# A change to a kernel

A Trainium2 kernel in raw Bass. Each change is traced through the code before it is run; then its result is given, and at the end why.

## The inputs

From the reference program:

~~~python
D_MODEL = 1024
BATCH = 1
SEQ = 256
DEPTH = 2
BLOCK = 128
EPS = 1e-6
NEG = -1e30
MLA_HEADS = 8
MLA_Q_RANK = 256
MLA_KV_RANK = 128
MLA_NOPE = 64
MLA_ROPE = 32
MLA_V = 64
MLA_WIDTH = MLA_HEADS * MLA_V
ROPE_THETA = 10000.0
SWA_HEADS = 8
SWA_KV_HEADS = 2
SWA_GROUP = SWA_HEADS // SWA_KV_HEADS
SWA_HEAD_DIM = 64
SWA_WINDOW = 128
SWA_WIDTH = SWA_HEADS * SWA_HEAD_DIM
SWA_KV_WIDTH = SWA_KV_HEADS * SWA_HEAD_DIM
DIFF_HEADS = 4
DIFF_HEAD_DIM = 64
DIFF_WIDTH = DIFF_HEADS * 2 * DIFF_HEAD_DIM
REL_BUCKETS = 32
REL_MAX_DIST = 128
REL_HEADS = SWA_HEADS + DIFF_HEADS
N_BRANCH = 3
IN_SPLITS = (MLA_Q_RANK, MLA_KV_RANK, MLA_ROPE, MLA_WIDTH,
             SWA_WIDTH, SWA_KV_WIDTH, SWA_KV_WIDTH, SWA_WIDTH,
             DIFF_WIDTH, DIFF_WIDTH, DIFF_WIDTH, DIFF_WIDTH,
             N_BRANCH * D_MODEL)
IN_COLS = sum(IN_SPLITS)
N_EVEN = (DEPTH + 1) // 2
N_ODD = DEPTH // 2
LRU_WIDTH = D_MODEL // 2
LRU_BLOCKS = 8
LRU_BLOCK = LRU_WIDTH // LRU_BLOCKS
TOP_K = 2
def setup_inputs(seed=0):
    out = dict(first_inputs(seed))
    for name, value in second_inputs(seed + 1).items():
        if name != "x":
            out[name + "_2"] = value
    return out
def setup_inputs(seed=0):
    import zlib
    import numpy as np
    out = dict(_drawn_inputs(seed))
    spreads = {}
    factors = {'g_q': 4.65,
     'sink': 8.0,
     'norm_mix_2': 2.936,
     'norm_ffn_2': 2.77,
     'norm_final_2': 8.11,
     'ev_ga_b_2': 8.0,
     'ev_gx_b_2': 8.0,
     'ev_f_b_2': 15.131,
     'od_gate_b_2': 5.156,
     'od_head_norm_2': 4.667}
    for name, (base, spread) in spreads.items():
        noise = np.random.default_rng([zlib.crc32(name.encode()), seed]).standard_normal(out[name].shape)
        drawn = base * np.exp(spread * noise) if base else spread * noise
        out[name] = __import__('jax').numpy.asarray(drawn.astype(out[name].dtype))
    for name, factor in factors.items():
        out[name] = (out[name] * factor).astype(out[name].dtype)
    return out
~~~

## The kernel

This version passes the check below. Parts that the changes do not touch are left out, as marked.

~~~python
from contextlib import ExitStack
import numpy as np
import concourse.bass as bass
from concourse import mybir
F32 = mybir.dt.float32
F32R = mybir.dt.float32r
I32 = mybir.dt.int32
U32 = mybir.dt.uint32
ALU = mybir.AluOpType
ACT = mybir.ActivationFunctionType
AX_X = mybir.AxisListType.X
P = 128
EPS = 1e-6
NEG = -1e30
HEAD = 64
# ... lines 16 to 18 left out
def shape_constants(S):
# ... lines 20 to 41 left out
    chunkmask = ((i // 64 == j // 64) & (j <= i))
# ... lines 43 to 47 left out
    before = (j < i)
    flip = np.eye(P)[::-1]
    iota = np.tile(np.arange(P)[None, :], (P, 1))
    out = dict(ident=np.eye(P), onehot=onehot, window=window, cos=cos, sin=sin, rot=rot, causal=causal,
               chunkmask=chunkmask, restart=restart, pick=pick, before=before,
# ... lines 53 to 57 left out
    def tick(self, sem, *step, by=1):
        self.counts[sem.name] = self.counts.get(sem.name, 0) + by
        self.counts[(sem.name, *step)] = self.counts[sem.name]
        return by
    def when(self, sem, *step):
        return self.known.get((sem.name, *step), 1)
def two_blocks(nc, A, C, out, known):
    _, S, D = A["x"].shape
    L = A["w_in"].shape[0]
    KD, NT = D // P, S // P
    FF = A["ev_ffn_w1_2"].shape[2]
    NE, _, FE = A["od_exp_w1_2"].shape[1:]
    SLOT, RING = 2176, 6
    ticks = Ticks(known)
    tick, when = ticks.tick, ticks.when
# ... lines 73 to 77 left out
    def split(t, *shape):
        if len(shape) == 2:
            return t.rearrange("p (a b) -> p a b", b=shape[1])
        if len(shape) == 3:
            return t.rearrange("p (a b c) -> p a b c", b=shape[1], c=shape[2])
        return t
# ... lines 84 to 87 left out
    BLK = 512
    EHALF, ERING = KD * BLK // 2, 14
    POOL = EHALF * ERING
    PIECE, PIECES = KD * P, 4
# ... lines 92 to 99 left out
    def place(*shape):
        n = int(np.prod(shape))
        t = pool[:, taken[0]:taken[0] + n]
        taken[0] += n
        assert taken[0] <= POOL, taken[0]
        return split(t, *shape)
    expert_ring = pool
    ident = sb("ident", P)
# ... lines 108 to 113 left out
    sq_flat = sb("sq", KD * S, within=dense)
    probs = split(sq_flat, 4, NT, S)
    sq = split(sq_flat, KD, S)
# ... lines 117 to 134 left out
    before, iota = mean[256], mean[128]
# ... lines 136 to 154 left out
    vc = place(NT, 512)
    window_sb = vc[0:12, 0]
    subsq = qn
    ada_sum, ada_product = place(2, S), place(KD, S)
    rot, cos, sin = place(P), place(S), place(S)
    taken[0] = 0
    mask = place(P)
    clog = place(S)
    conv = place(4, S + 3)
    xc, yr = place(4, S), place(4, S)
    qf, kf = place(2, 4, S), place(2, 4, S)
    vf = place(NT, 512)
    rg, ig, ag, ug = place(4, S), place(4, S), place(4, S), place(4, S)
    mixed = place(4, S)
    lru_w = place(2, 4, P)
    flogw = rg.rearrange("p a b -> p (a b)").rearrange("p (k n) -> p k n", k=KD)
    taken[0] = 0
    gq, gk, glog = place(4, S), place(4, S), place(4, S)
# ... lines 173 to 180 stand in the diff
    decay = place(4, 4)
    ERING_FIRST = 8
    assert taken[0] <= (ERING_FIRST - 2) * EHALF
    taken[0] = (ERING_FIRST - 2) * EHALF
    gz, go = place(8, S), place(8, S)
    assert taken[0] <= ERING_FIRST * EHALF
    taken[0] = 0
    hidden = place(4, S)
    silu = place(4, S)
    bank = [ctx.enter_context(nc.psum_tensor(f"bank{i}", [P, 512], F32))[:, :] for i in range(8)]
    vec_at, rows = {}, []
    def vector_rows(name, ap, n, dst):
        vec_at[name] = (len(rows) and rows[-1][3] or 0)
        rows.append((dst, ap, n, vec_at[name] + n))
# ... lines 195 to 197 left out
    NA = rows[-1][3]
    for name in ("g_q", "g_kv", "g_sub", "ev_conv_b_2", "ev_ga_b_2", "ev_gx_b_2", "ev_lambda_2", "od_gate_b_2",
# ... lines 200 to 203 left out
    def vec(name, i, n=1):
        a = vec_at[name] + i
        return vecs[:, a:a + n]
# ... lines 207 to 230 left out
    loaded_gla, loaded_moe = sem("loaded_gla"), sem("loaded_moe")
# ... lines 232 to 235 left out
    psum_ready = sem("psum_ready")
    act_step, dve_step = sem("act_step"), sem("dve_step")
    x_ready, h_ready, sq_ready, rstd_ready = sem("x_ready"), sem("h_ready"), sem("sq_ready"), sem("rstd_ready")
# ... lines 239 to 244 left out
    proj_ready = sem("proj_ready")
    tanh_ready = sem("tanh_ready")
    z_ready, cn_ready, rope_ready = sem("z_ready"), sem("cn_ready"), sem("rope_ready")
# ... lines 248 to 253 left out
    gla_act, gla_dve, gstate_ready = sem("gla_act"), sem("gla_dve"), sem("gstate_ready")
    gscore_ready, go_ready = sem("gscore_ready"), sem("go_ready")
# ... lines 256 to 265 left out
    def item(key, src, shape=None, copies=None):
# ... lines 267 to 270 left out
        at = (n % RING) * SLOT
# ... lines 272 to 281 left out
    for l in range(L):
# ... lines 283 to 290 left out
        for key, a, b in edges:
            if key == "qb":
                for i in range(2):
                    src = cols("w_in", l, a, b)
# ... lines 295 to 298 left out
            elif key == "ckv":
                src = cols("w_in", l, a, b)
# ... lines 301 to 328 left out
    for n, key in enumerate(EVEN_IN):
# ... lines 330 to 332 left out
    NF = FF // 256
    for i in range(NF + 1):
        if i < NF:
            item(("f1", i), cols("ev_ffn_w1_2", 0, 256 * i, 256 * i + 256))
            item(("f3", i), cols("ev_ffn_w3_2", 0, 256 * i, 256 * i + 256))
        if i > 0:
# ... lines 339 to 345 stand in the diff
        item(("odout", i), cols("od_w_out_2", 0, 256 * i, 256 * i + 256))
    item(("router",), cols("od_router_2", 0, 0, NE))
    pieces = [((key,), j) for key in EVEN_IN for j in range(2)] + [(("evout", i), j) for i in range(4) for j in range(2)]
    for i in range(NF + 1):
        if i < NF:
            pieces += [((w, i), j) for j in range(2) for w in ("f1", "f3")]
# ... lines 352 to 354 left out
    piece_no = {pc: n for n, pc in enumerate(pieces)}
    piece_used = {}
    def piece_source(n):
        key, j = pieces[n]
        tile = stream[where[key]][0]
        return tile[:, j] if key[0] == "f2" else tile[:, :, P * j:P * j + P]
    def piece_tiles(n, *shape):
        return [split(t[:, n % PIECES], *shape) for t in (piece_hi, piece_lo)]
    written, freed_at = {}, {}
    def wrote(*key):
        tick(psum_ready, *key)
        return 1
    def psum(eng, *key):
        eng.wait_ge(psum_ready, when(psum_ready, *key))
        return bank[known.get(("bank", *key), 0)]
# ... lines 370 to 376 left out
    SCALE = {"a": float(HEAD + ROPE) ** -0.5, "b": HEAD ** -0.5, "c": HEAD ** -0.5, "f": HEAD ** -0.5}
# ... lines 378 to 381 left out
    CHUNKS = 4
# ... lines 383 to 407 left out
    def at(sem, i, *step, items=0):
# ... lines 409 to 412 left out
    def _(pe):
# ... lines 414 to 416 left out
        def claim(group, key, freed_by, *step):
            n = order[group][turn[group] % 4]
            turn[group] += 1
            if n in busy:
                pe.wait_ge(busy[n][0], busy[n][1])
            busy[n] = (freed_by, when(freed_by, *step))
            ticks.counts[("bank", *key)] = n
            return bank[n]
        def take(*key):
            n = where[key]
            pe.wait_ge(slot_loaded[n % RING], loaded_at[n])
            return stream[n][0]
        def release(*key):
            freed_at[where[key]] = (psum_ready, ticks.counts["psum_ready"])
        def chunk(key, group, freed_by, step, K, left, right, cols=S, rows=P, base=0, fresh=None):
            b = claim(group, key, freed_by, *step)
            for k in range(K):
                if fresh:
                    pe.wait_ge(h_ready, when(h_ready, *fresh, k))
                m = nc.tensor.matmul(b[base:base + rows, 0:cols], left(k), right(k), start=(k == 0), stop=(k == K - 1))
            m.then_inc(psum_ready, wrote(*key))
            return b
        def mean_square(key, n, scale, tile=sq, first=0):
            b = claim("gemm", ("ms", *key), rstd_ready, *key)
            for k in range(n):
                pe.wait_ge(sq_ready, when(sq_ready, *key, k))
                m = nc.tensor.matmul(b[:, 0:S], mean[scale], tile[:, first + k], start=(k == 0), stop=(k == n - 1))
            m.then_inc(psum_ready, wrote("ms", *key))
        def project(slot, key, n, freed_by, src=h, K=KD, first=0, fresh=None):
            for m in range(n):
                chunk((*key, first + m), "gemm", freed_by, (*key, first + m), K,
                      lambda k: slot[:, k, P * m:P * m + P], lambda k: src[:, k], fresh=fresh if m == 0 else None)
        def project_tokens(slot, key, width, freed_by, src=h, K=KD, a=0):
# ... lines 450 to 465 left out
        def project_piece(item_key, j, key, freed_by, fresh=None):
            w = take_piece(item_key, j, KD, P)
            b = claim("gemm", key, freed_by, *key)
            for k in range(KD):
                if fresh:
                    pe.wait_ge(left_ready, when(left_ready, *fresh, k))
                m = product(b[:, 0:S], [t[:, k] for t in w], (left_hi[:, k], left_lo[:, k]), k == 0, k == KD - 1)
            m.then_inc(psum_ready, wrote(*key))
            release_piece(item_key, j)
        def project_tokens_pieces(item_key, key, freed_by):
            for j in range(2):
                take_piece(item_key, j)
            n = piece_no[item_key, 0] % PIECES
            w = [t[:, n:n + 2].rearrange("p j (k n) -> p j k n", k=KD) for t in (piece_hi, piece_lo)]
            b = claim("gemm", key, freed_by, *key)
            for t in range(NT):
                for k in range(KD):
                    m = product(b[:, t * 256:t * 256 + 256],
                                [a[:, k, t * P:t * P + P] for a in (left_hi, left_lo)], [a[:, :, k] for a in w],
                                k == 0, k == KD - 1)
            m.then_inc(psum_ready, wrote(*key))
            for j in range(2):
                release_piece(item_key, j)
# ... lines 489 to 522 left out
        def scores(u):
# ... lines 524 to 533 left out
            for t in range(NT):
                s = b[:, S * t:S * t + S]
                r = slice(HEAD * (i % 2), HEAD * (i % 2) + HEAD)
                tok = slice(P * t, P * t + P)
# ... lines 538 to 557 left out
        def values(u):
# ... lines 559 to 561 left out
            at = {"a": HEAD * i, "b": HEAD * (i // 4), "c": P * (i // 2)}[br]
# ... lines 563 to 596 left out
        for l in range(L):
# ... lines 598 to 676 left out
            slot = [None]
# ... lines 678 to 706 left out
        chunk(("flog",), "gemm", clog_ready, ("flog",), KD, lambda k: flogw[:, k], lambda k: h[:, k],
              fresh=("mix", 0))
        def project_rows(name):
            for c in range(4):
                project_piece((name + "1" * (c // 2),), c % 2, (name, c), proj_ready,
                              fresh=("mix", 0) if (name, c) == ("xr", 0) else None)
# ... lines 713 to 762 left out
        pe.wait_ge(proj_ready, when(proj_ready, "kf", 3))
        pe.wait_ge(clog_rows, when(clog_rows, "all"))
# ... lines 765 to 782 left out
        def clear_sums():
            for n in range(4):
                if 4 + n in busy:
                    pe.wait_ge(*busy.pop(4 + n))
                nc.tensor.matmul(bank[4 + n], zeros_sb[:, 0:P], zeros_sb, start=True, stop=False,
                                 skip_group_check=True)
# ... lines 789 to 797 left out
        def up(i):
            for j in range(2):
                b = claim("gemm", ("up", i, j), hidden_ready, "ffn", i, j)
                for a, name in enumerate(("f1", "f3")):
# ... lines 802 to 807 left out
                    m.then_inc(psum_ready, wrote("up", i, j, a))
                    release_piece((name, i), j)
        up(0)
        for i in range(NF):
            if i + 1 < NF:
                up(i + 1)
            for j in range(2):
                pe.wait_ge(hidden_ready, when(hidden_ready, "parts", i, j))
                m = down(i, j, i == NF - 1 and j == 1)
                m.then_inc(psum_ready, wrote("down", i, j))
                release_piece(("f2", i), j)
# ... lines 819 to 878 stand in the diff
        b = claim("gemm", ("logits",), route_ready, "logits")
        for t in range(NT):
            for k in range(KD):
                if t == 0:
                    pe.wait_ge(h_ready, when(h_ready, "ffn", 1, k))
                m = nc.tensor.matmul(b[:, 8 * t:8 * t + 8], h[:, k, P * t:P * t + P], w[:, k], start=(k == 0),
                                     stop=(k == KD - 1))
        m.then_inc(psum_ready, wrote("logits"))
        release("router")
        for name, src, ready in (("h", h, None), ("x", x, None)):
            for t in range(NT):
                for g in range(2):
                    b = claim("attn", (name + "tok", t, g), tok_ready, name, t, g)
                    for c in range(4):
                        m = nc.tensor.transpose(b[:, P * c:P * c + P], src[:, 4 * g + c, P * t:P * t + P], ident)
                    m.then_inc(psum_ready, wrote(name + "tok", t, g))
        pe.wait_ge(loaded_moe, when(loaded_moe, "all"))
# ... lines 896 to 903 left out
        m.then_inc(psum_ready, wrote("pos"))
# ... lines 905 to 924 left out
        for g, m in gather():
            m.then_inc(psum_ready, wrote("gather", g))
# ... lines 927 to 929 left out
        m.then_inc(item_products, tick(item_products, by=max(span(item_products), 1)))
        ticks.counts[("item_products", "begin")] = ticks.counts["item_products"]
        count = pe.value_load(item_count[0:1, 0:1].bitcast(I32), min_val=NE, max_val=MAXI)
        with pe.Fori(0, count) as i:
            def weights(q, a):
                pe.wait_ge(item_vector, at(item_vector, i, "lo", q))
# ... lines 936 to 994 left out
    def _(act):
        def fetch(s, dst, src, **how):
            act.dma_start(dst, src, **how).then_inc(s, tick(s, by=16))
        for dst, ap, n, end in rows:
# ... lines 999 to 1015 left out
        for dst, name in ((rot, "rot"), (cos, "cos"), (sin, "sin")):
# ... lines 1017 to 1036 left out
        def squares(key, n, src, ready, behind=lambda k: None):
# ... lines 1038 to 1041 left out
        def piece_upper(n):
            if n >= len(pieces):
                return
            i = where[pieces[n][0]]
            act.wait_ge(slot_loaded[i % RING], loaded_at[i])
            if n >= PIECES:
                act.wait_ge(psum_ready, piece_used[n - PIECES])
            src = piece_source(n)
            nc.scalar.activation(piece_tiles(n, *src.shape[1:])[0], src, ACT.Copy)\
                .then_inc(piece_hi_ready, tick(piece_hi_ready, n))
# ... lines 1052 to 1054 left out
        def root(*key, slot=0):
            b = psum(act, "ms", *key)
            nc.scalar.activation(rstd[:, slot], b[:, 0:S], ACT.Sqrt, bias=eps)\
                .then_inc(root_ready, tick(root_ready, *key))
        def copy_out(key, dst, n=S):
            b = psum(act, *key)
            nc.scalar.activation(dst, b[0:dst.shape[0], 0:n], ACT.Copy).then_inc(proj_ready, tick(proj_ready, *key))
        def half_tanh(key, dst):
            b = psum(act, *key)
            nc.scalar.activation(dst, b[:, 0:S], ACT.Tanh, scale=0.5).then_inc(tanh_ready, tick(tanh_ready, *key))
        def exps(u):
# ... lines 1066 to 1068 left out
            src = bank[known.get(("bank", "s", br, l, i), 0)] if br == "a" else None
            for t in range(NT):
                s = src[:, S * t:S * t + S] if br == "a" else sbias[:, n % 2, t]
                m = nc.scalar.activation(probs[:, n % 4, t], s, ACT.Exp, bias=nmx[:, n % 4, t:t + 1],
                                         scale=SCALE["a"] if br == "a" else 1.0, accum_out=den[:, n % 4, t:t + 1])
# ... lines 1074 to 1195 left out
        def lru_gate(g, c):
            b = psum(act, "lru", g, c)
            nc.scalar.activation((rg, ig)[g][:, c], b[:, 0:S], ACT.Tanh, scale=0.5,
                                 bias=halfb[:, 4 * g + c:4 * g + c + 1]).then_inc(lru_act, tick(lru_act, "gate", g, c))
# ... lines 1200 to 1230 left out
        nc.scalar.activation(ug, ug, ACT.Sqrt, scale=-1.0).then_inc(lru_act, tick(lru_act, "root"))
        def fox_exps(i):
# ... lines 1233 to 1238 left out
            m.then_inc(exp_ready, tick(exp_ready, "exp", "f", i))
# ... lines 1240 to 1248 left out
        def fox_v(j):
            b = psum(act, "vf", j)
            nc.scalar.activation(vf[:, :, 256 * j:256 * j + 256], b.rearrange("p (t n) -> p t n", t=NT), ACT.Copy)\
                .then_inc(proj_ready, tick(proj_ready, "vf", j))
# ... lines 1253 to 1273 left out
        for p in range(UP, piece_no[("gq",), 0]):
# ... lines 1275 to 1282 left out
            piece_upper(p + PIECES)
        squares(("mix", 1), KD, x, lambda k: (x_ready, when(x_ready, "ffn", k)))
        root("mix", 1)
        for k in range(KD):
            left_upper(("mix", 1), k, h[:, k], h_ready, when(h_ready, "mix", 1, k))
        act.wait_ge(psum_ready, when(psum_ready, "ms", "mix", 1))
        fetch(loaded_gla, chunkmask, C["chunkmask"])
        fetch(loaded_gla, restart, C["restart"])
# ... lines 1291 to 1317 stand in the diff
                .then_inc(gla_act, tick(gla_act, "enb", hd))
            nc.scalar.activation(decay[:, hd], glog[:, hd, 63:256:64], ACT.Exp).then_inc(gla_act, tick(gla_act, "decay", hd))
            for n in range(CHUNKS):
# ... lines 1321 to 1341 stand in the diff
        fetch(loaded_moe, before, C["before"])
        fetch(loaded_moe, iota, C["iota"])
        ticks.counts[("loaded_moe", "all")] = ticks.counts["loaded_moe"]
        for name, dst in (("h", h_tok), ("x", acc)):
            for t in range(NT):
                for g in range(2):
                    b = psum(act, name + "tok", t, g)
                    nc.scalar.activation(dst[:, t, 512 * g:512 * g + 512], b, ACT.Copy)\
                        .then_inc(tok_ready, tick(tok_ready, name, t, g))
        act.wait_ge(route_ready, when(route_ready, "diff"))
        nc.scalar.activation(route[:, 8:10, 1:2], route[:, 8:10, 0:1], ACT.Exp).then_inc(route_act, tick(route_act, "exp"))
        act.dma_start(norm_row, A["norm_final_2"].partition_broadcast(P)).then_inc(loaded_norm, tick(loaded_norm, by=16))
        GB = (7, 2)
        for g in range(2):
            psum(act, "gather", g)
            m = nc.scalar.activation(xe_hi[:, 4 * g:4 * g + 4].rearrange("p a b -> p (a b)"), bank[GB[g]], ACT.Copy)
            if g == 0:
                m.then_inc(route_act, tick(route_act, "xe0"))
        m.then_inc(item_scalar, tick(item_scalar, by=max(span(item_scalar), 1)))
# ... lines 1361 to 1368 left out
        with act.Fori(0, count) as i:
            for q, (w, blk, half) in enumerate(halves):
                act.wait_ge(expert_loaded[q % ERING], i * (16 * NH // ERING) + 16 * (q // ERING + 1))
                act.wait_ge(item_products, at(item_products, i, "half", q - 3) if q >= 3 else
# ... lines 1373 to 1377 left out
                for step, n in after(q):
                    if step == "hid":
                        act.wait_ge(item_products, at(item_products, i, "half", nth[3, n, 1]))
                        nc.scalar.activation(hid, bank[2 * (n % 2)], ACT.Silu)\
                            .then_inc(item_scalar, tick(item_scalar, "silu", n))
                    elif step == "hT":
                        act.wait_ge(item_products, at(item_products, i, "turned", n))
                        nc.scalar.activation(hT_hi.rearrange("p a b -> p (a b)"), bank[6], ACT.Copy)\
                            .then_inc(item_scalar, tick(item_scalar, "hT", n))
                    elif step == "gateT":
                        act.wait_ge(item_products, at(item_products, i, "gateT"))
                        nc.scalar.activation(gateT, bank[7][:, 0:S], ACT.Copy)\
                            .then_inc(item_scalar, tick(item_scalar, "gateT"))
                    elif step == "xe":
                        for g in range(2):
                            act.wait_ge(item_products, at(item_products, i, "gather", g))
                            nc.scalar.activation(xe_hi[:, 4 * g:4 * g + 4].rearrange("p a b -> p (a b)"), bank[GB[g]],
                                                 ACT.Copy).then_inc(item_scalar, tick(item_scalar, "xe", g))
# ... lines 1396 to 1402 left out
        nc.scalar.activation(ssum, ssum, ACT.Sqrt, scale=1.0 / D, bias=eps).then_inc(last_scalar, tick(last_scalar, "root"))
    @block.vector
    def _(dve):
        V = nc.vector
        def link(m):
            m.then_inc(dve_step, tick(dve_step))
            dve.wait_ge(dve_step, ticks.counts["dve_step"])
# ... lines 1410 to 1422 left out
        V.tensor_copy(vecs[:, 0:NA + NB], b[:, 0:NA + NB]).then_inc(vecs_ready, tick(vecs_ready, "all"))
# ... lines 1424 to 1475 left out
        def gate(name, dst, *key):
            dve.wait_ge(tanh_ready, when(tanh_ready, name, *key))
            V.scalar_tensor_tensor(dst, dst, 1.0, bank_of(name, *key)[:, 0:S], ALU.add, ALU.mult)\
                .then_inc(z_ready, tick(z_ready, name, *key))
        def stats(u):
# ... lines 1481 to 1483 left out
            src = b.rearrange("p (t k) -> p t k", t=NT)
            if br != "a":
                for t in range(NT):
                    bias = table[:, i if br == "b" else 8 + i // 2, P * (1 - t):P * (1 - t) + S]
# ... lines 1488 to 1490 left out
                src = sbias[:, n % 2]
# ... lines 1492 to 1548 left out
        for l in range(L):
# ... lines 1550 to 1601 left out
            for n, br in enumerate("abc"):
                for c in range(KD):
                    b = psum(dve, "wo" + br, l, c)
                    dst = h[:, c] if br == "a" else tmp[:, c % 2]
# ... lines 1606 to 1619 left out
        def piece_lower(n):
            if n >= len(pieces):
                return
            dve.wait_ge(piece_hi_ready, when(piece_hi_ready, n))
            src = piece_source(n)
            hi, lo = piece_tiles(n, *src.shape[1:])
            V.tensor_tensor(lo, src, hi.bitcast(F32), ALU.subtract).then_inc(piece_ready, tick(piece_ready, n))
            freed_at[where[pieces[n][0]]] = (piece_ready, ticks.counts["piece_ready"])
# ... lines 1628 to 1631 left out
        def normed(key, weights, parts=False):
# ... lines 1633 to 1653 left out
        V.scalar_tensor_tensor(tmp[:, 0], clog, -1.0, clog, ALU.mult, ALU.max).then_inc(clog_ready, tick(clog_ready, "abs"))
# ... lines 1655 to 1667 left out
        V.tensor_scalar(tmp[:, 0], tmp[:, 0], 1.0, None, ALU.add).then_inc(clog_ready, tick(clog_ready, "one"))
# ... lines 1669 to 1704 left out
        def fox_normalise(i):
            n = i % 4
            p = probs[:, n].rearrange("p a b -> p (a b)")
            dve.wait_ge(exp_ready, when(exp_ready, "exp", "f", i))
# ... lines 1709 to 1738 left out
        for p in range(UP, piece_no[("gq",), 0]):
# ... lines 1740 to 1752 left out
            piece_lower(p + PIECES)
        def add_sums(name, *key):
            dve.wait_ge(psum_ready, when(psum_ready, *key))
            for c in range(KD):
                V.tensor_tensor(x[:, c], bank[4 + c // 2][:, S * (c % 2):S * (c % 2) + S], x[:, c], ALU.add)\
                    .then_inc(x_ready, tick(x_ready, name, c))
# ... lines 1759 to 1770 stand in the diff
        dve.wait_ge(loaded_gla, when(loaded_gla, "all"))
# ... lines 1772 to 1814 stand in the diff
        V.tensor_copy(route[:, 0:2, 0:8], b[:, 0:16].rearrange("p (t e) -> p t e", e=8))\
            .then_inc(route_ready, tick(route_ready, "logits"))
        dve.wait_ge(route_ready, when(route_ready, "logits"))
        for t in range(NT):
            link(V.max(route[:, 2 + t, 0:8], route[:, t, 0:8]))
# ... lines 1820 to 1823 left out
        dve.wait_ge(route_act, when(route_act, "exp"))
# ... lines 1825 to 1846 left out
        dve.wait_ge(loaded_moe, when(loaded_moe, "all"))
# ... lines 1848 to 1853 left out
        V.tensor_scalar(second, b[:, 16:24], float(P), None, ALU.is_gt)\
            .then_inc(pos_ready, tick(pos_ready, "all"))
        dve.wait_ge(pos_ready, when(pos_ready, "all"))
# ... lines 1857 to 1879 left out
        m.then_inc(item_vector, tick(item_vector, by=max(span(item_vector), 1)))
# ... lines 1881 to 1886 left out
            V.tensor_tensor(a, bank[(2, 3, 6, 7)[r]], a, ALU.add).then_inc(sem, tick(sem, "add", r))
# ... lines 1888 to 1933 left out
    def _(pool_engine):
# ... lines 1935 to 1957 left out
        pool_engine.wait_ge(psum_ready, when(psum_ready, "ms", "sub", L - 1, 3))
        n = where[("flog",)]
        pool_engine.wait_ge(slot_loaded[n % RING], loaded_at[n])
        G.tensor_copy(flogw.rearrange("p k (a b) -> p k a b", b=8),
                      stream[n][0].unsqueeze(2).broadcast_to([P, KD, P // 8, 8]))\
            .then_inc(flog_spread, tick(flog_spread, "all"))
        freed_at[n] = (flog_spread, ticks.counts["flog_spread"])
        pool_engine.wait_ge(psum_ready, when(psum_ready, "ms", "mix", 0))
        G.memset(lru_w, 0.0).then_inc(lru_pool, tick(lru_pool, "cleared"))
        pool_engine.wait_ge(proj_ready, when(proj_ready, "yr", 3))
# ... lines 1968 to 1977 left out
        pool_engine.wait_ge(clog_sum, when(clog_sum, "all"))
        for e in range(2):
            own = 64 - 64 * e
            for dst, r, scale in ((qf, own, 1.0 / SCALE["f"]), (kf, own + 32, -1.0 / SCALE["f"])):
                G.tensor_scalar(dst[r:r + 32, e], clog[r:r + 32].unsqueeze(1).broadcast_to([32, 4, S]), scale, None,
                                ALU.mult).then_inc(clog_rows, tick(clog_rows, "all"))
                pool_engine.wait_ge(clog_rows, ticks.counts["clog_rows"])
    @block.sync
    def _(sp):
        sp.dma_start(xin, A["x"][0].rearrange("(t p) d -> p t d", p=P)).then_inc(x_in, tick(x_in, "x", by=16))
        sp.dma_start(ident, C["ident"]).then_inc(x_in, tick(x_in, "ident", by=16))
        w13 = {w: A[f"od_exp_w{w}_2"].rearrange("l e (a k p) f -> (l e) a p k f", a=2, p=P) for w in (1, 3)}
        w2 = A["od_exp_w2_2"].rearrange("l e (a k p) n -> (l e) a p k n", k=2, p=P)
        def load(e, q):
            w, blk, half = halves[q]
            dst = ring_slot(q)
            if w == 2:
                src, dst = w2[e, 2 * blk + half], split(dst, 2, D)
            else:
                src, dst = w13[w][e, half][:, :, BLK * blk:BLK * blk + BLK], split(dst, 4, BLK)
            sp.dma_start(dst, src).then_inc(expert_loaded[q % ERING], 16)
        sp.wait_ge(loaded_rows, when(loaded_rows, "all"))
        for n, (_, copies) in enumerate(stream):
            if n >= RING:
# ... lines 2002 to 2008 stand in the diff
        for q in range(ERING - 2, ERING):
            load(0, q)
        sp.wait_ge(route_ready, when(route_ready, "items"))
        count = sp.value_load(item_count[0:1, 0:1].bitcast(I32), min_val=NE, max_val=MAXI)
        def expert(i):
            return sp.value_load(item_expert[0:1, bass.ds(i, 1)].bitcast(I32), min_val=0, max_val=NE - 1)
        with sp.Fori(0, count - 1) as i:
            e, following = expert(i), expert(i + 1)
            for q in range(NH):
                sp.wait_ge(item_vector, at(item_vector, i, "lo", q))
# ... lines 2019 to 2023 left out
        for q in range(NH - ERING):
            sp.wait_ge(item_vector, at(item_vector, count, "lo", q, items=-1))
            load(e, q + ERING)
        for t in range(NT):
            sp.wait_ge(last_vector, when(last_vector, "out", t))
            sp.dma_start(out[0, P * t:P * t + P, :], acc[:, t]).then_inc(stored, tick(stored, by=16))
        sp.wait_ge(stored, ticks.counts["stored"])
# ... lines 2031 to 2054 left out
~~~

## The check

Each version is built for the chip and then run in the instruction-level simulator with its race detector on. The run must end, and the outputs must be finite and agree with the reference within bounds. A version can fail by a data race, a semaphore race, a deadlock, NaN or inf, wrong values, a read of memory that it has not written, or a refusal by the build. The simulator fills memory that was never written with NaN and refuses most reads of bytes that still belong to an earlier tile.

## Change 1, to the kernel above

~~~diff
--- before.py
+++ after.py
@@ -173,8 +173,8 @@
     gv = place(NT, 1024)
     qdec, kintra, kstate = place(4, S), place(4, S), place(4, S)
     kstate_t = place(4, NT, P)
-    gscore = place(2, P)
-    gstate = place(4, S)
+    gscore = place(4, NT, P)
+    gstate = split(pool[:, 0:3 * 4 * S], 3, 4, S)
     chunkmask, restart = place(P), place(S)
     w2lr = place(512)
     lr = place(S)
@@ -339,7 +339,7 @@
             item(("f2", i - 1), A["ev_ffn_w2_2"][0][256 * i - 256:256 * i].rearrange("(k p) n -> p k n", p=P))
     ODD_IN = ["gq", "gq1", "gk", "gk1", "gv", "gv1", "gv2", "gv3", "gg", "gg1", "gg2", "gg3"]
     for n, key in enumerate(ODD_IN):
-        if key == "gv":
+        if key == "gq":
             item(("lr",), cols("od_w_in_2", 0, 3072, 3088))
         item((key,), cols("od_w_in_2", 0, 256 * n, 256 * n + 256))
     for i in range(4):
@@ -819,60 +819,92 @@
         for n in range(4):
             busy[4 + n] = (x_ready, when(x_ready, "ffn", 2 * n + 1))
         mean_square(("mix", 1), KD, 1024)
+        w = take("lr")
+        chunk(("lr",), "gemm", proj_ready, ("lr",), KD, lambda k: w[:, k], lambda k: h[:, k], rows=16, fresh=("mix", 1))
+        release("lr")
         for name in ("gq", "gk"):
             for c in range(4):
                 project_piece((name + "1" * (c // 2),), c % 2, (name, c), proj_ready,
                               fresh=("mix", 1) if (name, c) == ("gq", 0) else None)
-        w = take("lr")
-        chunk(("lr",), "gemm", proj_ready, ("lr",), KD, lambda k: w[:, k], lambda k: h[:, k], rows=16)
-        release("lr")
-        project_tokens_pieces(("gv",), ("gv", 0), proj_ready)
-        pe.wait_ge(proj_ready, when(proj_ready, "lr"))
-        pe.wait_ge(loaded_gla, when(loaded_gla, "all"))
-        for c in range(4):
-            chunk(("glog", c), "gemm", gla_act, ("glog", c), 1, lambda k: w2lr[0:16, P * c:P * c + P],
-                  lambda k: lr[0:16, :])
-        for j in range(1, 4):
-            project_tokens_pieces(("gv" + str(j),), ("gv", j), proj_ready)
-        for hd in range(4):
-            pe.wait_ge(gla_dve, when(gla_dve, "kstate", hd))
-            b = claim("gemm", ("kst", hd), gla_act, "kst", hd)
-            for t in range(NT):
-                m = nc.tensor.transpose(b[:, P * t:P * t + P], kstate[:, hd, P * t:P * t + P], ident)
-            m.then_inc(psum_ready, wrote("kst", hd))
-            pe.wait_ge(gla_act, when(gla_act, "kst", hd))
-            o2 = [claim("attn", ("go", hd, e), gla_act, "o", hd, e) for e in range(2)]
-            for t in range(NT):
-                tok = slice(P * t, P * t + P)
-                b = claim("gemm", ("gs", hd, t), gscore_ready, hd, t)
-                nc.tensor.matmul(b[:, 0:P], kintra[:, hd, tok], qdec[:, hd, tok], start=True, stop=True)\
-                    .then_inc(psum_ready, wrote("gs", hd, t))
-                project_piece(("gg" + ["", "1", "2", "3"][hd],), t, ("gg", 2 * hd + t), z_ready)
-                pe.wait_ge(gscore_ready, when(gscore_ready, hd, t))
+                if (name, c) == ("gq", 0):
+                    pe.wait_ge(proj_ready, when(proj_ready, "lr"))
+                    pe.wait_ge(loaded_gla, when(loaded_gla, "all"))
+                    for d in range(4):
+                        chunk(("glog", d), "gemm", gla_act, ("glog", d), 1, lambda k: w2lr[0:16, P * d:P * d + P],
+                              lambda k: lr[0:16, :])
+        for j in range(4):
+            project_tokens_pieces(("gv" + str(j) * (j > 0),), ("gv", j), proj_ready)
+        def turn_keys(p):
+            pe.wait_ge(gla_dve, when(gla_dve, "kstate", 2 * p + 1))
+            b = claim("gemm", ("kst", p), gla_act, "kst", p)
+            for n in range(4):
+                m = nc.tensor.transpose(b[:, P * n:P * n + P],
+                                        kstate[:, 2 * p + n // 2, P * (n % 2):P * (n % 2) + P], ident)
+            m.then_inc(psum_ready, wrote("kst", p))
+        def chunk_scores(p):
+            b = claim("gemm", ("gs", p), gscore_ready, p)
+            for n in range(4):
+                hd, tok = 2 * p + n // 2, slice(P * (n % 2), P * (n % 2) + P)
+                m = nc.tensor.matmul(b[:, P * n:P * n + P], kintra[:, hd, tok], qdec[:, hd, tok], start=True, stop=True)
+            m.then_inc(psum_ready, wrote("gs", p))
+        def chunk_states(p):
+            pe.wait_ge(gla_act, when(gla_act, "kst", p))
+            for n in range(CHUNKS - 1):
+                t, r = n // 2, slice(64 * (n % 2), 64 * (n % 2) + 64)
+                b = claim("gemm", ("gst", p, n), gstate_ready, p, n)
                 for e in range(2):
-                    nc.tensor.matmul(o2[e][:, tok], gv[:, t, S * hd + P * e:S * hd + P * e + P],
-                                     gscore[:, t], start=True, stop=False, skip_group_check=True)
-                for q in range(2):
-                    n = 2 * t + q
-                    if n > 0:
-                        pe.wait_ge(gstate_ready, when(gstate_ready, hd, n - 1))
-                        for e in range(2):
-                            m = nc.tensor.matmul(o2[e][:, 64 * n:64 * n + 64], gstate[:, hd, P * e:P * e + P],
-                                                 qdec[:, hd, 64 * n:64 * n + 64], start=False, stop=True,
-                                                 skip_group_check=True)
-                            if n == CHUNKS - 1:
-                                m.then_inc(psum_ready, wrote("go", hd, e))
-                    if n < CHUNKS - 1:
-                        r = slice(64 * q, 64 * q + 64)
-                        b = claim("gemm", ("gst", hd, n), gstate_ready, hd, n)
-                        nc.tensor.matmul(b[:, 0:S], kstate_t[r, hd, t], gv[r, t, S * hd:S * hd + S],
-                                         start=True, stop=True).then_inc(psum_ready, wrote("gst", hd, n))
+                    hd = 2 * p + e
+                    m = nc.tensor.matmul(b[:, S * e:S * e + S], kstate_t[r, hd, t], gv[r, t, S * hd:S * hd + S],
+                                         start=True, stop=True)
+                m.then_inc(psum_ready, wrote("gst", p, n))
+        def head_outputs(hd):
+            b = claim("attn", ("go", hd), gla_act, "o", hd)
+            pe.wait_ge(gscore_ready, when(gscore_ready, hd // 2))
+            for e in range(2):
+                for t in range(NT):
+                    tok = slice(S * e + P * t, S * e + P * t + P)
+                    nc.tensor.matmul(b[:, tok], gv[:, t, S * hd + P * e:S * hd + P * e + P], gscore[:, hd, t],
+                                     start=True, stop=False, skip_group_check=True)
+            for n in range(1, CHUNKS):
+                pe.wait_ge(gstate_ready, when(gstate_ready, hd // 2, n - 1))
+                for e in range(2):
+                    tok = slice(S * e + 64 * n, S * e + 64 * n + 64)
+                    m = nc.tensor.matmul(b[:, tok], gstate[:, n - 1, hd, P * e:P * e + P],
+                                         qdec[:, hd, 64 * n:64 * n + 64], start=False, stop=True, skip_group_check=True)
+            m.then_inc(psum_ready, wrote("go", hd))
+        def gate_piece(c):
+            project_piece(("gg" + ["", "1", "2", "3"][c // 2],), c % 2, ("gg", c), z_ready)
+        turn_keys(0)
+        chunk_scores(0)
+        gate_piece(0)
+        chunk_states(0)
+        gate_piece(1)
+        turn_keys(1)
+        chunk_scores(1)
+        head_outputs(0)
+        head_outputs(1)
+        gate_piece(2)
+        chunk_states(1)
+        gate_piece(3)
+        for hd in range(2):
             mean_square(("gla", hd), 2, 256, first=2 * hd)
-        for c in range(8):
-            pe.wait_ge(go_ready, when(go_ready, "y", c))
+        head_outputs(2)
+        head_outputs(3)
+        gate_piece(4)
+        gate_piece(5)
+        for hd in range(2, 4):
+            mean_square(("gla", hd), 2, 256, first=2 * hd)
+        gate_piece(6)
+        gate_piece(7)
         for i in range(4):
             w = take("odout", i)
-            project(w, ("odout",), 2, x_ready, first=2 * i, src=go)
+            for j in range(2):
+                b = claim("gemm", ("odout", 2 * i + j), x_ready, "odout", 2 * i + j)
+                for k in range(KD):
+                    if i == j == 0:
+                        pe.wait_ge(go_ready, when(go_ready, "y", k))
+                    m = nc.tensor.matmul(b[:, 0:S], w[:, k, P * j:P * j + P], go[:, k], start=(k == 0), stop=(k == KD - 1))
+                m.then_inc(psum_ready, wrote("odout", 2 * i + j))
             release("odout", i)
         mean_square(("ffn", 1), KD, 1024)
         w = take("router")
@@ -1291,27 +1323,17 @@
         fetch(loaded_gla, w2lr[0:16, :], A["od_gate_w2_2"][0])
         ticks.counts[("loaded_gla", "all")] = ticks.counts["loaded_gla"]
         GQ, GV, GG = (piece_no[(key,), 0] for key in ("gq", "gv", "gg"))
-        for i, (name, dst) in enumerate((("gq", gq), ("gk", gk))):
-            for c in range(4):
-                copy_out((name, c), dst[:, c])
-                piece_upper(GQ + 4 * i + c + PIECES)
         copy_out(("lr",), lr[0:16, :])
+        def key_row(name, c):
+            copy_out((name, c), (gq if name == "gq" else gk)[:, c])
+            piece_upper(GQ + 4 * (name == "gk") + c + PIECES)
         def values_out(j):
             b = psum(act, "gv", j)
             nc.scalar.activation(gv[:, :, 256 * j:256 * j + 256], b.rearrange("p (t n) -> p t n", t=NT), ACT.Copy)\
                 .then_inc(proj_ready, tick(proj_ready, "gv", j))
             for n in range(2):
                 piece_upper(GV + 2 * j + n + PIECES)
-        values_out(0)
-        for c in range(4):
-            b = psum(act, "glog", c)
-            nc.scalar.activation(glog[:, c], b[:, 0:S], ACT.Identity, bias=vec("od_gate_b_2", c))\
-                .then_inc(gla_act, tick(gla_act, "glog", c))
-        act.wait_ge(gla_dve, when(gla_dve, "abs"))
-        nc.scalar.activation(kintra, kintra, ACT.Exp, scale=-1.0).then_inc(gla_act, tick(gla_act, "exp"))
-        act.wait_ge(gla_dve, when(gla_dve, "one"))
-        nc.scalar.activation(kintra, kintra, ACT.Ln).then_inc(gla_act, tick(gla_act, "ln"))
-        for hd in range(4):
+        def head_decays(hd):
             act.wait_ge(gla_dve, when(gla_dve, "b", hd))
             nc.scalar.activation(qdec[:, hd], glog[:, hd], ACT.Exp).then_inc(gla_act, tick(gla_act, "eb", hd))
             nc.scalar.activation(kintra[:, hd], glog[:, hd], ACT.Exp, scale=-1.0)\
@@ -1321,21 +1343,58 @@
                 nc.scalar.activation(kstate[:, hd, 64 * n:64 * n + 64], glog[:, hd, 64 * n:64 * n + 64], ACT.Exp,
                                      scale=-1.0, bias=glog[:, hd, 64 * n + 63:64 * n + 64])\
                     .then_inc(gla_act, tick(gla_act, "es", hd))
+        key_row("gq", 0)
+        for c in range(4):
+            b = psum(act, "glog", c)
+            nc.scalar.activation(glog[:, c], b[:, 0:S], ACT.Identity, bias=vec("od_gate_b_2", c))\
+                .then_inc(gla_act, tick(gla_act, "glog", c))
+        key_row("gq", 1)
+        act.wait_ge(gla_dve, when(gla_dve, "abs"))
+        nc.scalar.activation(kintra, kintra, ACT.Exp, scale=-1.0).then_inc(gla_act, tick(gla_act, "exp"))
+        key_row("gq", 2)
+        act.wait_ge(gla_dve, when(gla_dve, "one"))
+        nc.scalar.activation(kintra, kintra, ACT.Ln).then_inc(gla_act, tick(gla_act, "ln"))
+        key_row("gq", 3)
+        key_row("gk", 0)
+        for hd in range(4):
+            head_decays(hd)
             if hd < 3:
-                values_out(hd + 1)
-        for hd in range(4):
-            b = psum(act, "kst", hd)
-            nc.scalar.activation(kstate_t[:, hd].rearrange("p a b -> p (a b)"), b[:, 0:S], ACT.Copy)\
-                .then_inc(gla_act, tick(gla_act, "kst", hd))
+                key_row("gk", hd + 1)
+        for j in range(4):
+            values_out(j)
+        def keys_out(p):
+            b = psum(act, "kst", p)
+            nc.scalar.activation(kstate_t[:, 2 * p:2 * p + 2].rearrange("p a b c -> p (a b c)"), b, ACT.Copy)\
+                .then_inc(gla_act, tick(gla_act, "kst", p))
+        def gate_out(c):
+            half_tanh(("gg", c), gz[:, c])
+            piece_upper(GG + c + PIECES)
+        def head_out(hd):
+            b = psum(act, "go", hd)
+            m = nc.scalar.activation(sq[:, 2 * hd:2 * hd + 2].rearrange("p a b -> p (a b)"), b, ACT.Square)
             for e in range(2):
-                half_tanh(("gg", 2 * hd + e), gz[:, 2 * hd + e])
-                piece_upper(GG + 2 * hd + e + PIECES)
-            for e in range(2):
-                b = psum(act, "go", hd, e)
-                nc.scalar.activation(sq[:, 2 * hd + e], b[:, 0:S], ACT.Square)\
-                    .then_inc(sq_ready, tick(sq_ready, "gla", hd, e))
-                nc.scalar.activation(go[:, 2 * hd + e], b[:, 0:S], ACT.Copy).then_inc(gla_act, tick(gla_act, "o", hd, e))
-            root("gla", hd, slot=hd)
+                by = tick(sq_ready, "gla", hd, e)
+            m.then_inc(sq_ready, 2)
+            nc.scalar.activation(go[:, 2 * hd:2 * hd + 2].rearrange("p a b -> p (a b)"), b, ACT.Copy)\
+                .then_inc(gla_act, tick(gla_act, "o", hd))
+        keys_out(0)
+        gate_out(0)
+        gate_out(1)
+        keys_out(1)
+        head_out(0)
+        head_out(1)
+        gate_out(2)
+        gate_out(3)
+        root("gla", 0, slot=0)
+        root("gla", 1, slot=1)
+        head_out(2)
+        head_out(3)
+        gate_out(4)
+        gate_out(5)
+        root("gla", 2, slot=2)
+        root("gla", 3, slot=3)
+        gate_out(6)
+        gate_out(7)
         squares(("ffn", 1), KD, x, lambda k: (x_ready, when(x_ready, "odout", k)))
         root("ffn", 1)
         act.wait_ge(psum_ready, when(psum_ready, "ms", "ffn", 1))
@@ -1759,12 +1818,13 @@
         add_sums("ffn", "down", NF - 1, 1)
         normed(("mix", 1), lambda k: vec("norm_mix_2", 8 + k), parts=True)
         GQ, GV, GG = (piece_no[(key,), 0] for key in ("gq", "gv", "gg"))
-        for n in range(10):
-            piece_lower(GQ + n + PIECES)
+        piece_lower(GQ + PIECES)
         dve.wait_ge(gla_act, when(gla_act, "glog", 3))
         V.scalar_tensor_tensor(kintra, glog, -1.0, glog, ALU.mult, ALU.max).then_inc(gla_dve, tick(gla_dve, "abs"))
+        piece_lower(GQ + 1 + PIECES)
         dve.wait_ge(gla_act, when(gla_act, "exp"))
         V.tensor_scalar(kintra, kintra, 1.0, None, ALU.add).then_inc(gla_dve, tick(gla_dve, "one"))
+        piece_lower(GQ + 2 + PIECES)
         dve.wait_ge(gla_act, when(gla_act, "ln"))
         link(V.scalar_tensor_tensor(kstate, glog, 0.0, kintra, ALU.min, ALU.subtract))
         link(V.tensor_scalar(kstate, kstate, 1.0 / 16.0, None, ALU.mult))
@@ -1772,43 +1832,69 @@
         for hd in range(4):
             V.tensor_tensor_scan(glog[:, hd], restart, kstate[:, hd], 0.0, ALU.mult, ALU.add)\
                 .then_inc(gla_dve, tick(gla_dve, "b", hd))
-        dve.wait_ge(proj_ready, when(proj_ready, "gk", 3))
+        piece_lower(GQ + 3 + PIECES)
+        piece_lower(GQ + 4 + PIECES)
         for hd in range(4):
             dve.wait_ge(gla_act, when(gla_act, "es", hd))
             V.scalar_tensor_tensor(qdec[:, hd], gq[:, hd], float(P) ** -0.5, qdec[:, hd], ALU.mult, ALU.mult)
+            dve.wait_ge(proj_ready, when(proj_ready, "gk", hd))
             V.tensor_tensor(kintra[:, hd], gk[:, hd], kintra[:, hd], ALU.mult)
             V.tensor_tensor(kstate[:, hd], gk[:, hd], kstate[:, hd], ALU.mult)\
                 .then_inc(gla_dve, tick(gla_dve, "kstate", hd))
-            for n in range(2 * (hd < 3)):
-                piece_lower(GV + 2 * hd + 2 + n + PIECES)
-        for hd in range(4):
-            for n in range(CHUNKS):
-                if n % 2 == 0:
-                    b = psum(dve, "gs", hd, n // 2)
-                    V.tensor_tensor(gscore[:, n // 2], b[:, 0:P], chunkmask, ALU.mult)\
-                        .then_inc(gscore_ready, tick(gscore_ready, hd, n // 2))
-                    if n:
-                        gate("gg", gz[:, 2 * hd], 2 * hd)
-                        piece_lower(GG + 2 * hd + PIECES)
-                if n == CHUNKS - 1:
-                    continue
-                b = psum(dve, "gst", hd, n)
+            if hd < 3:
+                piece_lower(GQ + 5 + hd + PIECES)
+        for n in range(8):
+            piece_lower(GV + n + PIECES)
+        def mask_scores(p):
+            b = psum(dve, "gs", p)
+            V.tensor_tensor(gscore[:, 2 * p:2 * p + 2].rearrange("p a b c -> p (a b) c"),
+                            b.rearrange("p (a c) -> p a c", a=4), chunkmask.unsqueeze(1).broadcast_to([P, 4, P]), ALU.mult)\
+                .then_inc(gscore_ready, tick(gscore_ready, p))
+        def carry_states(p):
+            for n in range(CHUNKS - 1):
+                b = psum(dve, "gst", p, n)
                 if n == 0:
-                    m = V.tensor_copy(gstate[:, hd], b[:, 0:S])
+                    m = V.tensor_copy(gstate[:, 0, 2 * p:2 * p + 2].rearrange("p a b -> p (a b)"), b)
                 else:
-                    dve.wait_ge(gstate_ready, when(gstate_ready, hd, n - 1))
-                    m = V.scalar_tensor_tensor(gstate[:, hd], gstate[:, hd], decay[:, hd, n:n + 1], b[:, 0:S],
-                                               ALU.mult, ALU.add)
-                m.then_inc(gstate_ready, tick(gstate_ready, hd, n))
-            gate("gg", gz[:, 2 * hd + 1], 2 * hd + 1)
-            piece_lower(GG + 2 * hd + 1 + PIECES)
+                    dve.wait_ge(gstate_ready, when(gstate_ready, p, n - 1))
+                    for e in range(2):
+                        hd = 2 * p + e
+                        m = V.scalar_tensor_tensor(gstate[:, n, hd], gstate[:, n - 1, hd], decay[:, hd, n:n + 1],
+                                                   b[:, S * e:S * e + S], ALU.mult, ALU.add)
+                m.then_inc(gstate_ready, tick(gstate_ready, p, n))
+        def gated(c):
+            gate("gg", gz[:, c], c)
+            piece_lower(GG + c + PIECES)
+        def head_norm(hd):
             r = inverse_root("gla", hd, slot=hd)
-            dve.wait_ge(gla_act, when(gla_act, "o", hd, 1))
+            dve.wait_ge(gla_act, when(gla_act, "o", hd))
             for e in range(2):
                 c = 2 * hd + e
-                link(V.scalar_tensor_tensor(go[:, c], go[:, c], vec("od_head_norm_2", c), r, ALU.mult, ALU.mult))
+                m = V.scalar_tensor_tensor(go[:, c], go[:, c], vec("od_head_norm_2", c), r, ALU.mult, ALU.mult)
+            link(m)
+        def head_gate(hd):
+            for c in (2 * hd, 2 * hd + 1):
                 V.scalar_tensor_tensor(go[:, c], go[:, c], 0.5, gz[:, c], ALU.mult, ALU.mult)\
                     .then_inc(go_ready, tick(go_ready, "y", c))
+        mask_scores(0)
+        gated(0)
+        carry_states(0)
+        gated(1)
+        mask_scores(1)
+        gated(2)
+        carry_states(1)
+        gated(3)
+        for hd in range(2):
+            head_norm(hd)
+            head_gate(hd)
+        gated(4)
+        gated(5)
+        head_norm(2)
+        head_gate(2)
+        head_norm(3)
+        gated(6)
+        gated(7)
+        head_gate(3)
         residual("odout")
         normed(("ffn", 1), lambda k: vec("norm_ffn_2", 8 + k))
         b = psum(dve, "logits")
@@ -2002,7 +2088,7 @@
                 sp.wait_ge(*freed_at[n - RING])
             for tile, src in copies:
                 sp.dma_start(tile, src).then_inc(slot_loaded[n % RING], 16)
-        sp.wait_ge(psum_ready, when(psum_ready, "ms", "gla", 3))
+        sp.wait_ge(psum_ready, when(psum_ready, "gg", KD - 1))
         for q in range(ERING - 2):
             load(0, q)
         sp.wait_ge(psum_ready, when(psum_ready, "odout", KD - 1))
~~~

### Trace

1. The diff, in its order.
 - Pool: `gscore` grows to (4, NT, P). `gstate` becomes a view of pool elements 0..3071.
 - Items: `lr` is streamed before `gq`.
 - PE: `lr` and `glog` move forward. `kst`, `gs` and `gst` work on head pairs in gemm banks. `head_outputs` uses one attn bank per head. Gate pieces are interleaved. `odout` is written out as a loop.
 - ACT: `key_row`, `keys_out`, `head_out` (sq_ready raised by 2), roots in slots 0..3.
 - DVE: `mask_scores`, `carry_states`, `gated`, `head_norm`, `head_gate`.
 - SP: the expert loads wait for `("gg", 7)`.

2. Space. 3072 + 2048 + 3072 + 1024 + 1024 (gscore) + 128 + 256 + 512 + 256 + 16 = 11408. The assert allows 6 × 2048 = 12288. It fits.

3. Does `gstate` overwrite live data? `gq`, `gk` and `glog` sit at 0, 1024 and 2048, so the gstate slots lie over exactly those three. The readers of `gq` and `gk` are the DVE products before `carry_states`. `glog` is last read on ACT by the `es` activations of head 3, with `decay` earlier on the same strict FIFO, and DVE takes `dve.wait_ge(gla_act, when(gla_act, "es", hd))` for hd = 3 first. No reader remains. State n has its own slot, so PE reads of state n-1 meet no later write.

4. Does DVE read `gq[:, hd]` too early, before its `gk` wait? ACT issues all four `gq` rows before `head_decays(0)`, and DVE has waited for that head's `es`. The FIFO covers it.

5. Who writes `gv` before `chunk_states(0)`? ACT runs `values_out(0..3)` and then `keys_out(0)`. PE waits for `gla_act` at `("kst", 0)`. `head_outputs` follows that. Ordered.

6. Items and pieces. `lr` is item N, `gq` is N+1 and `gv1` is N+6, so only `gv1` needs `lr` released. The FFN loop splits up to GQ+3, needing only `gq` and `gq1`. Later uppers are GQ+4..GQ+7 with the `gq` rows, GV..GV+3 with the `gk` rows, GV+4..GV+11 with the values, and then GG+4 onward. The lowers are GQ+4, 5, 6 in the first waits, GQ+7 and GV after the scans, GV+1..GV+3 in the head loop, then GV+4..GV+11, and then GG+4 onward in `gated`. Each follows its upper, and each index appears once.

7. Is there a cycle over gemm banks? From `kst0` at turn 0: gs0 1, gg0 2, gst(0,0) 3, gst(0,1) 0, gst(0,2) 1, gg1 2, kst1 3, gs1 0, gg2 1, gst(1,0) 2, gst(1,1) 3, gst(1,2) 0, gg3 1, ms 2. Turn 0 reused needs `keys_out(0)`, and turn 1 needs `mask_scores(0)`. gg1 needs `gated(0)`, which DVE runs before `carry_states(0)`. kst1 needs state (0,0), whose input is already issued. gst(1,0) needs `gated(1)`. No wait points forward.

8. Keys. `("kst", p)`, `("gs", p)`, `("gst", p, n)`, `("go", hd)`, gla_act `("o", hd)`, gscore_ready `p` and gstate_ready `(p, n)` are each ticked under the name waited for. In `head_out` two ticks match `m.then_inc(sq_ready, 2)`, so waits for k = 0 and k = 1 are both met after the square.

9. Shapes. `kst` puts head n//2 and token block n%2 at column 128n, matching the flattened `kstate_t[:, 2p:2p+2]`. `gs` matches `p (a b) c`. The `gst` bank holds two 256-column heads. All of these are single matmuls or transposes with no later accumulation, so starting four times in one bank does no harm.

10. Does `head_outputs` accumulate correctly? It has one bank b of 512 columns (2 KiB). The first loop issues `start=True, stop=False` for (e,t) = (0,0) columns 0..127, (0,1) 128..255, (1,0) 256..383, (1,1) 384..511. The Trainium skill's PSUM page states that a first matmul clears the written bits of the whole 2 KiB bank on the quadrants it writes, whatever columns it covers, leaving data in place. All outputs cover 128 partitions. After the first, bits are set on 0..127. The second clears them and sets 128..255. The third leaves only 256..383, and the fourth only 384..511.

11. The second loop uses `start=False`.
 - n = 1, e = 0: columns 64..127 have clear bits, so the state product overwrites the chunk's score product.
 - n = 1, e = 1: columns 320..383 are clear, overwritten.
 - n = 2, e = 0: columns 128..191 are overwritten. n = 2, e = 1: 384..447 are set, added correctly.
 - n = 3, e = 0: columns 192..255 are overwritten. n = 3, e = 1: 448..511 are added.

 So the masked within-chunk part is lost for three chunks of the first value half and one chunk of the second, in every head.

12. Did the old order have this trouble? It gave each e its own bank, and issued t = 0 start, then n = 1 added on 64..127, and only afterwards t = 1 start, with n = 2 and 3 added on 128..255. The t = 1 start cleared finished columns only. The new order opens all four groups first. `skip_group_check=True` stands on these matmuls, so the group check is switched off for them.

13. Are the wrong numbers visible? The lost term holds each token's own key and value and those of up to 63 neighbours. Squares and `go` both come from this bank, so normalisation rescales the error instead of removing it. It passes through `odout` into x, then routing and the experts. All values stay finite.

14. Remaining places. `odout` waits for `("y", k)` for all eight k at its first product. In `head_norm`, `link(m)` on the second op covers both on the same queue. `root("gla", 3)` precedes `squares(("ffn", 1))`, so sq is free. SP's `("gg", 7)` comes after `ms` gla 3 on PE, so the pool is no less protected than before.

15. Forecast: ordering, space and bank turns hold. The fault in steps 10 and 11 is certain on every schedule: repeated bit clears in one bank turn additions into overwrites, giving finite values that differ from the reference.

Verdict before the run: it gives wrong values (chance of passing: 4 in 100).

### Result

The version failed with a data race.

~~~text
RaceCondition: Single-core race (core 0)
READ(pool) without proper synchronization with prior op WRITE(pool) which is DVE instruction #1127, but this READ is only synchronized with DVE instructions through #1126.
Prior Instruction I-11214 : DVE TensorScalarPtr wait:S[tanh_ready]>=79 out=[dt.float32@pool_set+13824:[[28672, 128], [1, 256]]] in=[dt.float32@pool_set+13824:[[28672, 128], [1, 256]], 1, dt.float32@bank2_set:[[512, 128], [1, 256]]] op0=AluOpType.add reverse0=False op1=AluOpType.mult reverse1=False apply_transpose=False is_tensor_scalar_addr=False is_scalar_tensor_tensor=True is_tensor_tensor_scan=False negate_second_output=False  update:S[z_ready]++1
Current Instruction I-11217 : DVE TensorScalarPtr out=[dt.float32@pool_set+15872:[[28672, 128], [1, 256]]] in=[dt.float32@pool_set+15872:[[28672, 128], [1, 256]], 0.5, dt.float32@pool_set+13824:[[28672, 128], [1, 256]]] op0=AluOpType.mult reverse0=False op1=AluOpType.mult reverse1=False apply_transpose=False is_tensor_scalar_addr=False is_scalar_tensor_tensor=True is_tensor_tensor_scan=False negate_second_output=False  update:S[go_ready]++1
~~~

## Trying a fix

The message: I-11217 on DVE reads pool+13824, which I-11214 writes as DVE instruction #1127, while the reader is synchronised only through #1126. `gz` starts at 6 × 2048 = 12288 and `go` at 14336, so these are `gz[:, 6]` and `go[:, 6]`: `gated(6)` writes and `head_gate(3)` reads. Heads 0 to 2 have both gates before the `link(m)` of `head_norm`; the change puts `head_norm(3)` before `gated(6)`, leaving rows 6 and 7 uncovered. A repair must wait for their writes. One wait on `z_ready` for row 7 counts row 6 too and keeps the new order. No other `head_gate` needs it. Steps 10 and 11 hold for a second fault: each group in `head_outputs` must finish before another starts in its bank.

~~~diff
--- before.py
+++ after.py
@@ -866,10 +866,10 @@
                     nc.tensor.matmul(b[:, tok], gv[:, t, S * hd + P * e:S * hd + P * e + P], gscore[:, hd, t],
                                      start=True, stop=False, skip_group_check=True)
-            for n in range(1, CHUNKS):
-                pe.wait_ge(gstate_ready, when(gstate_ready, hd // 2, n - 1))
-                for e in range(2):
-                    tok = slice(S * e + 64 * n, S * e + 64 * n + 64)
-                    m = nc.tensor.matmul(b[:, tok], gstate[:, n - 1, hd, P * e:P * e + P],
-                                         qdec[:, hd, 64 * n:64 * n + 64], start=False, stop=True, skip_group_check=True)
+                    for n in range(max(1, 2 * t), 2 * t + 2):
+                        pe.wait_ge(gstate_ready, when(gstate_ready, hd // 2, n - 1))
+                        tok = slice(S * e + 64 * n, S * e + 64 * n + 64)
+                        m = nc.tensor.matmul(b[:, tok], gstate[:, n - 1, hd, P * e:P * e + P],
+                                             qdec[:, hd, 64 * n:64 * n + 64], start=False, stop=True,
+                                             skip_group_check=True)
             m.then_inc(psum_ready, wrote("go", hd))
         def gate_piece(c):
@@ -1895,4 +1895,5 @@
         gated(6)
         gated(7)
+        dve.wait_ge(z_ready, when(z_ready, "gg", 7))
         head_gate(3)
         residual("odout")
~~~

The `z_ready` wait orders both last gate rows before `head_gate(3)`, and every increment it counts is already issued on DVE, so it cannot block. In `head_outputs` each score product now gets its state products before the next `start=True`, so later clears touch finished columns only. The state waits are the old ones, repeated for the second half, and point backward. The remaining risk is an unseen fault after `gg` 7, in `odout` or the expert loads. Chance of passing: 87 in 100.

The patched version passed the check.

The pass confirms that nothing else in the check stood behind the two faults; neither hunk ran alone, so neither is proven alone, and the patched version was not run on a chip. It cures the race, and gives up an overlap: the second value half's score products now stand behind all state waits. "must finish before another starts" is too strong: `start=True` on the bank's first product only would also serve.

## Why change 1 failed

The deciding rule, shown by the message and by the code's own `link`, is that queue order does not cover a same-engine read after write. The old code ran both gates before the `link(...)` of each head. That wait covered them.

The second fault falls under the PSUM page's rule: a start clears the written bits of the whole bank on its quadrants, and a product without a start overwrites where the bit is clear. The old code had one bank for each value half and added a block's states before the next start.

On a chip this pair is likely harmless. The Trainium skill's VectorE page says such a read can be stale but that one intervening Vector op removed it as measured. `gated(7)` stands before the read of `gz[:, 6]`, and the product for c = 6 before that of `gz[:, 7]` (not run).

The trace in hindsight. Step 14 went wrong. It read "`link(m)` on the second op covers both on the same queue", which is true of `go`, and never asked what orders the other operand, `gz[:, c]`. Step 15 then declared that "ordering, space and bank turns hold".

Steps 10 to 12 stand by the PSUM page. The race ended the run, so wrong values were not observed, and no run tried the race's cure alone. The patched version lacks this second fault: it issues each block's state products directly after that block's start. Step 15 and the verdict were wrong to forecast finite wrong values as the result: the check reported the race. The sum in step 2 (11408) and the columns in steps 10 and 11 recount correctly.

To carry over. When reordering moves a Vector-engine producer past the last same-engine wait before its consumer, check every operand of that consumer, for the last loop trip too, against a wait that stands after its own writer and counts it or something ordered after it.
